# A change to a kernel

A Trainium2 kernel in Tile. Each change is traced through the code before it is run; then its result is given, and at the end why.

## The inputs

From the reference program:

~~~python
D_MODEL = 1024
BATCH = 1
SEQ = 512
DEPTH = 1
HEAD_DIM = 64
SB_HEADS = 8
DIL_PAIRS = ((128, 1), (512, 4), (2048, 16))
DIL_HEADS_PER_GROUP = 4
DIL_HEADS = DIL_HEADS_PER_GROUP * len(DIL_PAIRS)
SB_WIDTH = SB_HEADS * HEAD_DIM
DIL_WIDTH = DIL_HEADS * HEAD_DIM
DIL_OUT_WIDTH = DIL_HEADS_PER_GROUP * HEAD_DIM
IN_WIDTH = 3 * SB_WIDTH + 3 * DIL_WIDTH + 2 * D_MODEL
D_FF = ((8 * D_MODEL + 3 * 256 - 1) // (3 * 256)) * 256
Q_BLOCK = 128
RMS_EPS = 1e-6
ALIBI_MAX_BIAS = 8.0
SPLITS = tuple(int(c) for c in np.cumsum([SB_WIDTH, SB_WIDTH, SB_WIDTH, DIL_WIDTH, DIL_WIDTH, DIL_WIDTH, D_MODEL]))
kernel_name = "hybrid_stickbreak_dilated_gated"
_drawn_inputs = setup_inputs
def setup_inputs(seed: int = 0) -> dict:
    key = jax.random.key(seed)
    ks = jax.random.split(key, 11)
    f32 = jnp.float32
    def nrm(k, shape, fan_in):
        return jax.random.normal(k, shape, f32) * (fan_in ** -0.5)
    return {
        "x": jax.random.normal(ks[0], (BATCH, SEQ, D_MODEL), f32),
        "norm_mix_g": 1.0 + 0.01 * jax.random.normal(ks[1], (DEPTH, D_MODEL), f32),
        "w_in": nrm(ks[2], (DEPTH, D_MODEL, IN_WIDTH), D_MODEL),
        "w_sb_up": nrm(ks[3], (DEPTH, SB_WIDTH, D_MODEL), SB_WIDTH),
        "w_dil_up": nrm(ks[4], (DEPTH, DIL_OUT_WIDTH, D_MODEL), DIL_OUT_WIDTH),
        "w_out": nrm(ks[5], (DEPTH, D_MODEL, D_MODEL), D_MODEL),
        "norm_ffn_g": 1.0 + 0.01 * jax.random.normal(ks[6], (DEPTH, D_MODEL), f32),
        "w_ffn_in": nrm(ks[7], (DEPTH, D_MODEL, 2 * D_FF), D_MODEL),
        "w_ffn_out": nrm(ks[8], (DEPTH, D_FF, D_MODEL), D_FF),
        "norm_final_g": 1.0 + 0.01 * jax.random.normal(ks[9], (D_MODEL,), f32),
    }
def setup_inputs(seed=0):
    import zlib
    import numpy as np
    out = dict(_drawn_inputs(seed))
    spreads = {}
    factors = {'norm_mix_g': 8.0, 'norm_ffn_g': 7.821, 'norm_final_g': 5.701}
    for name, (base, spread) in spreads.items():
        noise = np.random.default_rng([zlib.crc32(name.encode()), seed]).standard_normal(out[name].shape)
        drawn = base * np.exp(spread * noise) if base else spread * noise
        out[name] = __import__('jax').numpy.asarray(drawn.astype(out[name].dtype))
    for name, factor in factors.items():
        out[name] = (out[name] * factor).astype(out[name].dtype)
    return out
~~~

## The kernel

This version passes the check below.

~~~python
import math
from contextlib import ExitStack, nullcontext
import concourse.bass as bass
import concourse.bass_isa as bass_isa
import concourse.tile as tile
from concourse import mybir
from concourse._compat import with_exitstack
from concourse.masks import make_identity
F32 = mybir.dt.float32
F32R = mybir.dt.float32r
BF16 = mybir.dt.bfloat16
AF = mybir.ActivationFunctionType
ALU = mybir.AluOpType
P = 128
S = 512
D = 1024
KD = D // P
DFF = 2816
KF = DFF // P
EPS = 1e-6
NEG = -(2.0 ** 100)
NOSYNC = mybir.DependencyInfo(mybir.DependencyClass.NoSync, mybir.DependencyReason.SCHED_ONLY)
BANKS = {"proj": 2, "att": 5, "o": 1}
RAW, NT, NR, NQ, NS = 3, 13, 8, 16, 8
@with_exitstack
def trunk_kernel(ctx, tc, xT, gains, w_in, w_up, w_o, w_f, w_d, bias, out):
    nc = tc.nc
    V, A, G, T = nc.vector, nc.scalar, nc.gpsimd, nc.tensor
    cp = ctx.enter_context(tc.tile_pool(name="cp", bufs=1))
    wp = ctx.enter_context(tc.tile_pool(name="wp", bufs=3))
    xp = ctx.enter_context(tc.tile_pool(name="xp", bufs=1))
    pp = ctx.enter_context(tc.tile_pool(name="pp", bufs=2, space=bass.MemoryType.PSUM))
    def bank(tag, name):
        return pp.tile([P, S], F32, tag=tag, name=name, bufs=BANKS[tag])
    warm = cp.tile([P, P], BF16)
    V.memset(warm, 0.0)
    pw = bank("o", "warm")
    for _ in range(9):
        T.matmul(pw, warm, warm.unsqueeze(1).to_broadcast([P, 4, P]), start=True, stop=True)
    A.preload_act_table_set("natural_log_exp_and_others")
    chunks = []
    def add_chunks(ap, n, per):
        for i in range(n):
            chunks.append((ap[i], per))
    add_chunks(w_in, 46, 1024)
    add_chunks(w_up, 8, 768)
    add_chunks(w_o, 8, 1024)
    add_chunks(w_f, 44, 1024)
    for f in range(KD):
        for o, n in ((0, 1024), (1024, 1024), (2048, 768)):
            chunks.append((w_d[f][:, o:o + n], n))
    raws, parts = {}, {}
    state = {"dma": 0, "split": 0}
    def dma_chunk(i):
        ap, n = chunks[i]
        r = wp.tile([P, 1024], F32, tag="raw", name=f"raw{i}", bufs=RAW)
        nc.sync.dma_start(out=r[:, :n], in_=ap)
        raws[i] = r
    def split_chunk(i):
        n = chunks[i][1]
        r = raws.pop(i)
        hi = wp.tile([P, 1024], F32R, tag="whi", name=f"whi{i}")
        lo = wp.tile([P, 1024], F32R, tag="wlo", name=f"wlo{i}")
        A.copy(hi[:, :n], r[:, :n])
        V.tensor_tensor(out=lo[:, :n], in0=r[:, :n], in1=hi[:, :n].bitcast(F32), op=ALU.subtract)
        parts[i] = (hi, lo)
    def weights(i, ahead=2):
        with tc.high_priority() if i > 4 else nullcontext():
            while state["split"] <= min(i + ahead, len(chunks) - 1):
                j = state["split"]
                while state["dma"] <= min(j + 2, len(chunks) - 1):
                    dma_chunk(state["dma"])
                    state["dma"] += 1
                split_chunk(j)
                state["split"] += 1
        return parts[i]
    def mm3(ps, shi, slo, mhi, mlo, first, last):
        T.matmul(ps, shi, mhi, start=first, stop=False)
        T.matmul(ps, shi, mlo, start=False, stop=False)
        T.matmul(ps, slo, mhi, start=False, stop=last)
    def split_to(hi, lo, src):
        A.copy(hi, src)
        V.tensor_tensor(out=lo, in0=src, in1=hi.bitcast(F32), op=ALU.subtract)
    xs, xh, xl = [], [], []
    sqp = ctx.enter_context(tc.tile_pool(name="sqp", bufs=2))
    gt = cp.tile([P, 24], F32)
    nc.gpsimd.dma_start(out=gt, in_=gains)
    def norm_split(k, x, gcol, hi, lo):
        g = gt[:, gcol + k:gcol + k + 1]
        i = A.mul(hi, x, g)
        V.scalar_tensor_tensor(out=lo, in0=x, scalar=g, in1=hi.bitcast(F32), op0=ALU.mult, op1=ALU.subtract)
        return i
    def norm_square(k, x, acc, name, after=None):
        sq = acc if k == 0 else sqp.tile([P, S], F32, tag="sq", name=f"sq{name}_{k}")
        i = A.activation(sq, x, AF.Square)
        if after is not None:
            tc.add_manual_dep(i.ins, after.ins.name, NOSYNC, reason="issue order")
        if k:
            G.tensor_tensor(out=acc, in0=acc, in1=sq, op=ALU.add)
    attp = tc.tile_pool(name="attp", bufs=1)
    ap_ = attp.__enter__()
    acc1 = cp.tile([P, S], F32, tag="acc", name="acc1")
    for i in range(2):
        raws[i] = wp.tile([P, 1024], F32, tag="raw", name=f"raw{i}", bufs=RAW)
        parts[i] = tuple(wp.tile([P, 1024], F32R, tag=f"w{t}", name=f"w{t}{i}") for t in ("hi", "lo"))
    state.update(dma=2, split=2)
    for k in range(KD):
        if k % 2 == 0:
            cs = slice(k * P, (k + 2) * P)
            for i in range(2):
                nc.sync.dma_start(out=raws[i][:, cs], in_=w_in[i][:, cs])
                if i == 0:
                    x = ap_.tile([P, S], F32, tag="t", name=f"x{k}", bufs=NT)
                    nc.sync.dma_start(out=x, in_=xT[k])
                    xs.append(x)
        else:
            x = ap_.tile([P, S], F32, tag="t", name=f"x{k}", bufs=NT)
            nc.sync.dma_start(out=x, in_=xT[k])
            xs.append(x)
    for k in range(KD):
        cs = slice(k * P, (k + 2) * P)
        if k % 2 == 0:
            split_to(parts[0][0][:, cs], parts[0][1][:, cs], raws[0][:, cs])
        hi = xp.tile([P, S], F32R, tag=f"xh{k}", name=f"xh{k}")
        lo = xp.tile([P, S], F32R, tag=f"xl{k}", name=f"xl{k}")
        last_split = norm_split(k, xs[k], 0, hi, lo)
        if k % 2 == 0:
            split_to(parts[1][0][:, cs], parts[1][1][:, cs], raws[1][:, cs])
        xh.append(hi)
        xl.append(lo)
    for k in range(KD):
        norm_square(k, xs[k], acc1, "1", last_split)
    ident = cp.tile([P, P], F32)
    make_identity(nc, ident)
    idb = cp.tile([P, P], BF16)
    V.tensor_copy(idb, ident)
    ones = cp.tile([P, P], F32)
    G.memset(ones, 1.0)
    mh = cp.tile([P, 8], F32)
    G.memset(mh, -0.5)
    tri0 = ap_.tile([P, S], F32, tag="t", name="tri0", bufs=NT)[:, :P]
    G.memset(tri0, -1.0)
    G.affine_select(out=tri0, in_=tri0, pattern=[[-1, P]], compare_op=ALU.is_ge, fill=0.0, base=0, channel_multiplier=1)
    tri = cp.tile([P, P], F32R)
    V.tensor_copy(tri, tri0)
    mask0 = ap_.tile([P, S], F32, tag="t", name="mask0", bufs=NT)[:, :2 * P].rearrange("p (a b) -> p a b", a=2)
    G.memset(mask0, NEG)
    G.affine_select(out=mask0, in_=mask0, pattern=[[0, 2], [-1, P]], compare_op=ALU.is_ge, fill=0.0, base=0, channel_multiplier=1)
    mask = cp.tile([P, 2, P], BF16)
    V.tensor_copy(mask, mask0)
    def blk(t, kind, c):
        if kind == 0:
            return t[:, c * P:(c + 1) * P]
        return t.rearrange("p (i c) -> p c i", c=4)[:, c, :]
    def row_factors(acc, sq, n, name):
        ps = bank("o" if name in "12" else "att", f"ss{name}")
        for t in (acc, sq):
            for j in range(n if t is not None else 0):
                T.matmul(ps[:, j:j + 1], blk(t, j // 4, j % 4), ones[:, 0:1], start=t is acc and j == 0,
                         stop=t is sq or sq is None, skip_group_check=True)
        ms = cp.tile([P, 8], F32, tag="ms", name=f"ms{name}")
        i = V.tensor_scalar(out=ms[:, :n], in0=ps[:, :n], scalar1=1.0 / D, scalar2=EPS, op0=ALU.mult, op1=ALU.add)
        r = cp.tile([P, 8], F32, tag="r", name=f"r{name}")
        G.tensor_tensor(out=r[:, :n], in0=ms[:, :n], in1=mh[:, :n], op=ALU.pow)
        return r, i
    def broadcast_rows(r, c0, n, name):
        dg = sqp.tile([P, S], F32, tag="sq", name=f"dg{name}")
        for c in range(n):
            d = dg[:, c * P:(c + 1) * P]
            if c % 2:
                A.mul(d, ident, r[:, c:c + 1])
            else:
                V.tensor_scalar_mul(d, ident, r[:, c:c + 1])
        ps = bank("o" if name in "12" else "att", f"rb{name}")
        T.matmul(ps[:, :n * P], ones, dg[:, :n * P], start=True, stop=True)
        return ps
    with tc.high_priority():
        r1, _ = row_factors(acc1, None, 8, "1")
        rbp = broadcast_rows(r1, 0, 4, "1")
        rb = cp.tile([P, S], F32, tag="rb", name="rb1")
        V.tensor_copy(rb, rbp)
    ci = [0]
    def next_weights(ahead=2):
        w = weights(ci[0], ahead)
        ci[0] += 1
        return w
    def product(ps, mh_, ml_, w, nk, first=True, last=True, k0=0):
        hi, lo = w
        for k in range(nk):
            cs = slice(k * P, (k + 1) * P)
            mm3(ps, hi[:, cs], lo[:, cs], mh_[k0 + k], ml_[k0 + k], first and k == 0, last and k == nk - 1)
    def proj_feature(name, scale=None, ps=None, blocks=False):
        if ps is None:
            ps = bank("proj", f"pj{name}")
            product(ps, xh, xl, next_weights(), KD)
        o = ap_.tile([P, S], F32, tag="qk", name=name, bufs=NQ)
        view = (lambda t, out=False: t.rearrange("p (c i) -> p i c" if out else "p (i c) -> p i c", c=4)) if blocks else (lambda t, out=False: t)
        with tc.high_priority():
            if scale is None:
                V.tensor_tensor(out=view(o, True), in0=view(ps), in1=view(rb), op=ALU.mult)
            else:
                V.scalar_tensor_tensor(out=view(o, True), in0=view(ps), scalar=scale, in1=view(rb), op0=ALU.mult, op1=ALU.mult)
        return o
    def proj_token(name, kind, wide):
        v = ap_.tile([P, 4, wide], F32, tag=name, name=name)
        nk = 1024 // wide
        if wide == 512:
            banks = [bank("att", f"pv{name}{c}") for c in range(4)]
            order = [(j, c) for j in range(KD // nk) for c in range(4)]
            w = {}
        else:
            w = {0: next_weights(), 1: next_weights(1)}
            order = [(j, c) for c in range(4) for j in range(KD // nk)]
            banks = {}
        for j, c in order:
            if j not in w:
                w[j] = next_weights()
            if c not in banks if wide != 512 else False:
                banks[c] = bank("proj", f"pv{name}{c}")
            ps = banks[c][:, :wide]
            whi, wlo = w[j]
            for i in range(nk):
                k = j * nk + i
                cs = slice(i * wide, (i + 1) * wide)
                mm3(ps, blk(xh[k], kind, c), blk(xl[k], kind, c), whi[:, cs], wlo[:, cs], k == 0, k == KD - 1)
            if j == KD // nk - 1:
                with tc.high_priority():
                    A.mul(v[:, c, :], ps, r1[:, 4 * kind + c:4 * kind + c + 1])
        return v
    def tt(name):
        return ap_.tile([P, S], F32, tag="t", name=name, bufs=NT)
    def rt(name):
        return ap_.tile([P, S], F32R, tag="rr", name=name, bufs=NR)
    def stack(name):
        return ap_.tile([P, S], F32R, tag="st", name=name, bufs=NS)
    o_hi, o_lo = [], []
    def split_out(name, src):
        if name[0] == "s":
            hi = ap_.tile([P, S], F32R, tag=f"oh{name}", name=f"oh{name}")
            lo = ap_.tile([P, S], F32R, tag=f"ol{name}", name=f"ol{name}")
        else:
            hi, lo = stack(f"oh{name}"), stack(f"ol{name}")
        split_to(hi, lo, src)
        o_hi.append(hi)
        o_lo.append(lo)
    def sb_pair(n, q, k, v, hb):
        hs = [slice(0, 64), slice(64, 128)]
        ks, qa, qb = [], [], []
        for h in range(2):
            ks.append(stack(f"ks{n}{h}"))
            qa.append(stack(f"qa{n}{h}"))
            qb.append(stack(f"qb{n}{h}"))
            A.copy(ks[h][hs[0]], k[hs[h]])
            V.tensor_tensor(out=ks[h][hs[1]], in0=k[hs[h]], in1=ks[h][hs[0]].bitcast(F32), op=ALU.subtract)
            for r in hs:
                A.copy(qa[h][r], q[hs[h]])
                V.tensor_tensor(out=qb[h][r], in0=q[hs[h]], in1=qa[h][r].bitcast(F32), op=ALU.subtract)
        def score(ps, o, h, a, start):
            ps = ps[:, o:o + S - a * P]
            if a < 3:
                T.matmul(ps, ks[h][:, a * P:(a + 1) * P], qa[h][:, a * P:], start=start, stop=False, skip_group_check=True)
                T.matmul(ps, ks[h][:, a * P:(a + 1) * P], qb[h][:, a * P:], start=False, stop=False, skip_group_check=True)
            else:
                T.matmul(ps, k[hs[h], a * P:], q[hs[h], a * P:], start=start, stop=False, skip_group_check=True)
        def scores(name, parts, masked):
            ps = bank("att", f"z{n}{name}")
            for i, (h, a, o) in enumerate(parts):
                score(ps, o, h, a, i == 0)
            T.matmul(ps.rearrange("p (a b) -> p a b", b=P)[:, masked, :], idb, mask[:, :len(parts)], start=False, stop=False, skip_group_check=True)
            return ps
        def breaks(name, ps):
            t = tt(f"t{n}{name}")
            A.activation(t, ps, AF.Abs)
            A.activation(t, t, AF.Exp, scale=-1.0)
            A.activation(t, t, AF.Ln, bias=1.0)
            V.scalar_tensor_tensor(out=t, in0=ps, scalar=0.0, in1=t, op0=ALU.max, op1=ALU.add)
            hi, lo = rt(f"h{n}{name}"), rt(f"l{n}{name}")
            split_to(hi, lo, t)
            T.matmul(ps, tri, hi, start=False, stop=False, skip_group_check=True)
            T.matmul(ps, tri, lo, start=False, stop=True, skip_group_check=True)
            return ps, t
        def total(name, t):
            r = tt(f"r{n}{name}")
            G.partition_all_reduce(r, t, P, bass_isa.ReduceOp.add)
            return r
        def later(ps, t, cs, r):
            V.tensor_tensor(out=t[:, cs], in0=ps[:, cs], in1=r, op=ALU.subtract)
            A.activation(t[:, cs], t[:, cs], AF.Exp)
        def plain(ps, t, cols):
            v = lambda y: y.rearrange("p (a b) -> p a b", b=P)[:, cols, :]
            A.activation(v(t), v(ps), AF.Exp)
        z13 = [scores(f"x{h}", [(h, 1, 0), (h, 3, 384)], slice(0, 4, 3)) for h in range(2)]
        z2 = scores("y", [(0, 2, 0), (1, 2, 256)], slice(0, 4, 2))
        b13 = [breaks(f"x{h}", z13[h]) for h in range(2)]
        b2 = breaks("y", z2)
        r13 = [total(f"x{h}", b13[h][1]) for h in range(2)]
        r2 = total("y", b2[1])
        plain(*b2, slice(0, 4, 2))
        for h in range(2):
            o = 256 * h
            later(*b2, slice(o + 128, o + 256), r13[h][:, 384:512])
            G.tensor_tensor(out=r2[:, o + 128:o + 256], in0=r2[:, o + 128:o + 256], in1=r13[h][:, 384:512], op=ALU.add)
            plain(*b13[h], slice(0, 4, 3))
            later(*b13[h], slice(128, 384), r2[:, o:o + 256])
            G.tensor_tensor(out=r13[h][:, 128:384], in0=r13[h][:, 128:384], in1=r2[:, o:o + 256], op=ALU.add)
        z0 = [scores(f"z{h}", [(h, 0, 0)], slice(0, 1)) for h in range(2)]
        b0 = [breaks(f"z{h}", z0[h]) for h in range(2)]
        for h in range(2):
            plain(*b0[h], slice(0, 1))
            later(*b0[h], slice(128, 512), r13[h][:, 0:384])
        po = bank("o", f"o{n}")
        for a in range(4):
            for h in range(2):
                if a == 0:
                    m = b0[h][1]
                elif a == 1:
                    m = b13[h][1][:, 0:384]
                elif a == 2:
                    m = b2[1][:, 256 * h:256 * h + 256]
                else:
                    m = b13[h][1][:, 384:512]
                c = (hb + h) * 64
                T.matmul(po[hs[h], a * P:], v[:, a, c:c + 64], m, start=a == 0, stop=a == 3, skip_group_check=True)
        split_out(f"s{n}", po)
    def by_token(t):
        return t.rearrange("p (c i) -> p i c", c=4)
    def by_block(t):
        return t.rearrange("p (i c) -> p i c", c=4)
    def dil_pair(n, q, k, v):
        hs = [slice(0, 64), slice(64, 128)]
        cb = [slice(c * P, (c + 1) * P) for c in range(4)]
        tl = [[], []]
        for g in range(4):
            ps = [bank("att", f"d{n}{h}{g}") for h in range(2)]
            gq = g % 3
            for c in range(1 if g == 3 else 0, 4):
                for h in range(2):
                    T.matmul(ps[h][:, cb[c]], k[gq][hs[h], cb[c - 1 if g == 3 else c]], q[gq][hs[h], cb[c]], start=True, stop=True)
            for h in range(2):
                t = tt(f"p{n}{h}{g}")
                c0 = 1 if g == 3 else 0
                vt = lambda y: y[:, c0 * P:].rearrange("p (c i) -> p c i", i=P)
                V.tensor_tensor(out=vt(t), in0=vt(ps[h]), in1=bt[:, 2 * n + h, g, :].unsqueeze(1).to_broadcast([P, 4 - c0, P]), op=ALU.add)
                tl[h].append(t)
        sums = []
        for h in range(2):
            t0, t1, t2, t3 = tl[h]
            m = tt(f"m{n}{h}")
            mb = tt(f"mb{n}{h}")
            V.tensor_tensor(out=mb, in0=t1, in1=t2, op=ALU.max)
            V.tensor_tensor(out=by_block(m), in0=by_block(t0), in1=by_token(mb), op=ALU.max)
            V.tensor_tensor(out=m[:, P:], in0=m[:, P:], in1=t3[:, P:], op=ALU.max)
            G.partition_all_reduce(mb, m, P, bass_isa.ReduceOp.max)
            for g, t in enumerate(tl[h]):
                if g in (1, 2):
                    V.tensor_tensor(out=by_token(t), in0=by_token(t), in1=by_block(mb), op=ALU.subtract)
                    A.activation(t, t, AF.Exp)
                else:
                    s = slice(P if g == 3 else 0, S)
                    V.tensor_tensor(out=t[:, s], in0=t[:, s], in1=mb[:, s], op=ALU.subtract)
                    A.activation(t[:, s], t[:, s], AF.Exp)
            G.tensor_tensor(out=m, in0=t1, in1=t2, op=ALU.add)
            G.tensor_tensor(out=by_block(mb), in0=by_block(t0), in1=by_token(m), op=ALU.add)
            G.tensor_tensor(out=mb[:, P:], in0=mb[:, P:], in1=t3[:, P:], op=ALU.add)
            sums.append(mb)
        pn = [bank("o", f"n{n}"), bank("att", f"nb{n}")]
        for g in (1, 2, 0, 3):
            o = pn[g in (1, 2)]
            for c in range(1 if g == 3 else 0, 4):
                for h in range(2):
                    cl = (2 * n + h) * 64
                    T.matmul(o[hs[h], cb[c]], v[g % 3][:, c - 1 if g == 3 else c, cl:cl + 64], tl[h][g][:, cb[c]],
                             start=g < 2 and c == 0, stop=g > 1 and c == 3, skip_group_check=True)
        pl = bank("att", f"dl{n}")
        for h in range(2):
            T.matmul(pl[hs[h]], ones[:, :64], sums[h], start=True, stop=True)
        rl = tt(f"rl{n}")
        nb = tt(f"ns{n}")
        A.copy(nb, pn[1])
        V.reciprocal(rl, pl)
        nt = tt(f"nt{n}")
        V.tensor_tensor(out=by_block(nt), in0=by_block(pn[0]), in1=by_token(nb), op=ALU.add)
        V.tensor_tensor(out=rl, in0=nt, in1=rl, op=ALU.mult)
        split_out(f"d{n}", rl)
    vs = None
    for n in range(4):
        first = [None, None]
        if n == 0:
            first = [bank("proj", f"first{i}") for i in range(2)]
            w = [next_weights(1 - i) for i in range(2)]
            for j in range(KD):
                for i in range(2):
                    cs = slice(j * P, (j + 1) * P)
                    mm3(first[i], w[i][0][:, cs], w[i][1][:, cs], xh[j], xl[j], j == 0, j == KD - 1)
        q = proj_feature(f"sq{n}", 0.125, first[0])
        k = proj_feature(f"sk{n}", None, first[1])
        if n == 0:
            vs = proj_token("vs", 0, 512)
        sb_pair(n, q, k, vs, 2 * n)
    bt = ap_.tile([P, 4, 512], F32, tag="vs", name="bt").rearrange("p a (b c) -> p a b c", b=4)
    nc.gpsimd.dma_start(out=bt.rearrange("p a b c -> p (a b c)"), in_=bias)
    qd, kd, vd = [], [], []
    for g in range(3):
        qd.append([proj_feature(f"dq{g}{i}", 0.125, blocks=g > 0) for i in range(2)])
        kd.append([proj_feature(f"dk{g}{i}", blocks=g > 0) for i in range(2)])
        if g == 0:
            vd.append(proj_token("vd0", 0, 256))
    v12 = proj_token("vd12", 1, 512)
    vd += [v12[:, :, 0:256], v12[:, :, 256:512]]
    for n in range(2):
        dil_pair(n, [t[n] for t in qd], [t[n] for t in kd], vd)
    gs, gd = [], []
    for f in range(KD):
        gs.append(proj_feature(f"gs{f}"))
        gd.append(proj_feature(f"gd{f}"))
    mhi, mlo = [], []
    for f in range(KD):
        whi, wlo = next_weights()
        p1 = bank("att", f"us{f}")
        product(p1, o_hi, o_lo, (whi, wlo), 4)
        p2 = bank("att", f"ud{f}")
        product(p2, o_hi, o_lo, (whi[:, 512:], wlo[:, 512:]), 2, k0=4)
        A.activation(gs[f], gs[f], AF.Sigmoid)
        A.activation(gd[f], gd[f], AF.Sigmoid)
        V.tensor_tensor(out=gs[f], in0=p1, in1=gs[f], op=ALU.mult)
        V.tensor_tensor(out=gd[f], in0=p2, in1=gd[f], op=ALU.mult)
        V.tensor_tensor(out=gs[f], in0=gs[f], in1=gd[f], op=ALU.add)
        hi = xp.tile([P, S], F32R, tag=f"xh{f}", name=f"mh{f}")
        lo = xp.tile([P, S], F32R, tag=f"xl{f}", name=f"ml{f}")
        split_to(hi, lo, gs[f])
        mhi.append(hi)
        mlo.append(lo)
    attp.__exit__(None, None, None)
    fp = ctx.enter_context(tc.tile_pool(name="fp", bufs=1))
    x2, uh, ul = [], [], []
    acc2 = cp.tile([P, S], F32, tag="acc", name="acc2")
    xall = fp.tile([P, KD, S], F32)
    for f in range(KD):
        x = xall[:, f, :]
        nc.gpsimd.dma_start(out=x, in_=xT[f])
        ps = bank("proj", f"po{f}")
        product(ps, mhi, mlo, next_weights(), KD)
        V.tensor_tensor(out=x, in0=ps, in1=x, op=ALU.add)
        hi = fp.tile([P, S], F32R, tag=f"uh{f}", name=f"uh{f}")
        lo = fp.tile([P, S], F32R, tag=f"ul{f}", name=f"ul{f}")
        norm_split(f, x, 8, hi, lo)
        norm_square(f, x, acc2, "2")
        x2.append(x)
        uh.append(hi)
        ul.append(lo)
    with tc.high_priority():
        r2, _ = row_factors(acc2, None, 4, "2")
        rbp2 = broadcast_rows(r2, 0, 4, "2")
        rb2 = cp.tile([P, S], F32, tag="rb", name="rb2")
        V.tensor_copy(rb2, rbp2)
    hh, hl = [], []
    for i in range(KF):
        pg = bank("att", f"pg{i}")
        product(pg, uh, ul, next_weights(), KD)
        pu = bank("att", f"pu{i}")
        product(pu, uh, ul, next_weights(), KD)
        a = fp.tile([P, S], F32, tag="fa", name=f"fa{i}", bufs=2)
        b = fp.tile([P, S], F32, tag="fb", name=f"fb{i}", bufs=2)
        V.tensor_tensor(out=a, in0=pg, in1=rb2, op=ALU.mult)
        A.activation(a, a, AF.Silu)
        V.tensor_tensor(out=b, in0=pu, in1=rb2, op=ALU.mult)
        V.tensor_tensor(out=a, in0=a, in1=b, op=ALU.mult)
        if i < KD:
            hi = xp.tile([P, S], F32R, tag=f"xh{i}", name=f"hh{i}")
            lo = xp.tile([P, S], F32R, tag=f"xl{i}", name=f"hl{i}")
        else:
            hi = fp.tile([P, S], F32R, tag=f"hh{i}", name=f"hh{i}")
            lo = fp.tile([P, S], F32R, tag=f"hl{i}", name=f"hl{i}")
        split_to(hi, lo, a)
        hh.append(hi)
        hl.append(lo)
    acc3 = cp.tile([P, S], F32, tag="acc", name="acc3")
    def finish_block(f, ps, cs):
        x = x2[f][:, cs]
        added = V.tensor_tensor(out=x, in0=ps[:, cs], in1=x, op=ALU.add)
        if f < KD - 1:
            sq = acc3 if f == 0 else sqp.tile([P, S], F32, tag="sq", name=f"sq3_{f}")
            A.activation(sq, x, AF.Square)
            if f:
                G.tensor_tensor(out=acc3, in0=acc3, in1=sq, op=ALU.add)
        else:
            A.activation(lsq[:, cs], x, AF.Square)
        A.mul(x, x, gt[:, 16 + f:17 + f])
        return added
    for f in range(KD - 1):
        ps = bank("proj", f"pd{f}")
        for j, nk in ((0, 8), (8, 8), (16, 6)):
            product(ps, hh, hl, next_weights(), nk, j == 0, j == 16, k0=j)
        finish_block(f, ps, slice(0, S))
    ws = [next_weights(2 - j) for j in range(3)]
    lsq = sqp.tile([P, S], F32, tag="sq", name="lsq")
    hs = S // 2
    def scale_rows(cs, rb3, rs3, parts, after=()):
        for i, (eng, f, n) in enumerate(parts):
            y = xall[:, f:f + n, cs]
            if eng is G:
                for j in range(n):
                    G.tensor_tensor(out=y[:, j], in0=y[:, j], in1=rs3, op=ALU.mult)
                continue
            op = V.tensor_tensor(out=y, in0=y, in1=rb3[:, :hs].unsqueeze(1).to_broadcast([P, n, hs]), op=ALU.mult)
            if after:
                tc.add_manual_dep(op.ins, after[min(i // 2, len(after) - 1)].ins.name, NOSYNC, reason="issue order")
        for _, f, n in parts:
            nc.sync.dma_start(out=out[f:f + n, :, cs].rearrange("f p t -> p f t"), in_=xall[:, f:f + n, cs])
    pending = None
    for half in range(2):
        cs = slice(half * hs, (half + 1) * hs)
        ps = bank("proj", f"pd7{half}")
        for w, j, nk in zip(ws, (0, 8, 16), (8, 8, 6)):
            product(ps[:, cs], [t[:, cs] for t in hh], [t[:, cs] for t in hl], w, nk, j == 0, j == 16, k0=j)
        added = finish_block(KD - 1, ps, cs)
        if half:
            pw = bank("proj", "warm2")
            for _ in range(4):
                T.matmul(pw, warm, warm.unsqueeze(1).to_broadcast([P, 4, P]), start=True, stop=True)
        r3, ms3 = row_factors(acc3[:, cs], lsq[:, cs], 2, f"3{half}")
        rb3 = broadcast_rows(r3, 0, 2, f"3{half}")
        rs3 = sqp.tile([P, S], F32, tag="sq", name=f"rs3{half}")[:, :hs]
        A.copy(rs3, rb3[:, :hs])
        if half:
            scale_rows(*pending, [(V, 0, 2), (V, 2, 2), (V, 4, 2), (G, 6, 2)], after=(added, ms3))
            scale_rows(cs, rb3, rs3, [(V, 0, 1), (V, 1, 2), (V, 3, 2), (G, 6, 2), (V, 5, 1)])
        pending = (cs, rb3, rs3)
def _layout(inputs, np):
    def feature(w, cols):
        k = w.shape[0] // P
        return w[:, cols].reshape(k, P, P).transpose(1, 0, 2).reshape(P, k * P)
    def token(w, wide):
        n = D * wide // (P * 1024)
        return list(w.reshape(n, D // (P * n), P, wide).transpose(0, 2, 1, 3).reshape(n, P, 1024))
    def fb(c0, i):
        return slice(c0 + i * P, c0 + (i + 1) * P)
    w = inputs["w_in"][0]
    ch = []
    for n in range(4):
        ch.append(feature(w, fb(0, n)))
        ch.append(feature(w, fb(512, n)))
        if n == 0:
            ch += token(w[:, 1024:1536], 512)
    for g in range(3):
        ch += [feature(w, fb(1536, 2 * g + i)) for i in range(2)]
        ch += [feature(w, fb(2304, 2 * g + i)) for i in range(2)]
        if g == 0:
            ch += token(w[:, 3072:3328], 256)
    ch += token(w[:, 3328:3840], 512)
    for f in range(KD):
        ch.append(feature(w, fb(3840, f)))
        ch.append(feature(w, fb(4864, f)))
    wf, wd = inputs["w_ffn_in"][0], inputs["w_ffn_out"][0]
    fch = []
    for i in range(KF):
        fch.append(feature(wf, fb(0, i)))
        fch.append(feature(wf, fb(DFF, i)))
    up = [np.concatenate([feature(inputs["w_sb_up"][0], fb(0, f)), feature(inputs["w_dil_up"][0], fb(0, f))], axis=1) for f in range(KD)]
    gains = [inputs[n].reshape(KD, P).transpose(1, 0) for n in ("norm_mix_g", "norm_ffn_g", "norm_final_g")]
    return {
        "in_xT_dram": inputs["x"][0].transpose(1, 0).reshape(KD, P, S),
        "in_gains_dram": np.concatenate(gains, axis=1),
        "in_w_in_dram": np.stack(ch),
        "in_w_up_dram": np.stack(up),
        "in_w_out_dram": np.stack([feature(inputs["w_out"][0], fb(0, f)) for f in range(KD)]),
        "in_w_ffn_in_dram": np.stack(fch),
        "in_w_ffn_out_dram": np.stack([feature(wd, fb(0, f)) for f in range(KD)]),
    }
def _alibi(np):
    slopes = np.exp2(-8.0 * np.arange(1, 13, dtype=np.float32) / np.float32(12)).astype(np.float32)
    kk, qq = np.arange(P)[:, None], np.arange(P)[None, :]
    t = np.zeros((P, 4, 4, P), np.float32)
    for h in range(4):
        same = (kk % 4) == (qq % 4)
        cases = [
            (slopes[h], qq - kk, qq >= kk, 1),
            (slopes[4 + h], qq - kk, qq >= kk, 4),
            (slopes[8 + h], qq // 4 - kk // 4, same & (qq >= kk), 16),
            (slopes[h], P + qq - kk, kk >= qq, 1),
        ]
        for g, (sl, dist, ok, dil) in enumerate(cases):
            t[:, h, g, :] = np.where(ok, -(sl * (dist * dil).astype(np.float32)), np.float32(-1e30))
    return t.reshape(P, 16 * P)
def kernel(**inputs):
    import numpy as np
    import concourse.bacc as bacc
    from concourse.bass_utils import run_bass_kernel_spmd
    inputs = {n: np.asarray(a) for n, a in inputs.items()}
    arrays = {n: np.ascontiguousarray(a) for n, a in _layout(inputs, np).items()}
    arrays["in_bias_dram"] = _alibi(np)
    nc = bacc.Bacc("TRN2", target_bir_lowering=False, num_devices=1)
    args = [nc.dram_tensor(n, a.shape, mybir.dt.from_np(a.dtype), kind="ExternalInput").ap() for n, a in arrays.items()]
    args.append(nc.dram_tensor("out_0_dram", (KD, P, S), F32, kind="ExternalOutput").ap())
    with tile.TileContext(nc, schedule_with_timeline_sim=True) as tc:
        trunk_kernel(tc, *args)
    r = run_bass_kernel_spmd(nc, [arrays], core_ids=[0])
    got = r.results[0]["out_0_dram"]
    return np.ascontiguousarray(got.reshape(D, S).transpose(1, 0)).reshape(1, S, D)
~~~

## The check

Each version is built for the chip and then run in the instruction-level simulator with its race detector on. The run must end, and the outputs must be finite and agree with the reference within bounds. A version can fail by a data race, a semaphore race, a deadlock, NaN or inf, wrong values, a read of memory that it has not written, or a refusal by the build. The simulator fills memory that was never written with NaN and refuses most reads of bytes that still belong to an earlier tile. Tile gives a tile its slot at its first write; tiles of one tag take their slots in the order in which the code first writes them, while other ready work may be reordered; a deadlock over slots is found when the kernel is built.

## Change 1, to the kernel above

~~~diff
--- before.py
+++ after.py
@@ -21,7 +21,7 @@
 NEG = -(2.0 ** 100)
 NOSYNC = mybir.DependencyInfo(mybir.DependencyClass.NoSync, mybir.DependencyReason.SCHED_ONLY)
 BANKS = {"proj": 2, "att": 5, "o": 1}
-RAW, NT, NR, NQ, NS = 3, 13, 8, 16, 8
+RAW, NT, NR, NQ, NS = 3, 14, 10, 16, 4
 @with_exitstack
 def trunk_kernel(ctx, tc, xT, gains, w_in, w_up, w_o, w_f, w_d, bias, out):
     nc = tc.nc
@@ -143,6 +143,8 @@
     G.affine_select(out=tri0, in_=tri0, pattern=[[-1, P]], compare_op=ALU.is_ge, fill=0.0, base=0, channel_multiplier=1)
     tri = cp.tile([P, P], F32R)
     V.tensor_copy(tri, tri0)
+    less = cp.tile([P, P], F32R)
+    V.tensor_scalar_mul(less, ones, -1.0)
     mask0 = ap_.tile([P, S], F32, tag="t", name="mask0", bufs=NT)[:, :2 * P].rearrange("p (a b) -> p a b", a=2)
     G.memset(mask0, NEG)
     G.affine_select(out=mask0, in_=mask0, pattern=[[0, 2], [-1, P]], compare_op=ALU.is_ge, fill=0.0, base=0, channel_multiplier=1)
@@ -245,82 +247,64 @@
         o_lo.append(lo)
     def sb_pair(n, q, k, v, hb):
         hs = [slice(0, 64), slice(64, 128)]
-        ks, qa, qb = [], [], []
-        for h in range(2):
-            ks.append(stack(f"ks{n}{h}"))
-            qa.append(stack(f"qa{n}{h}"))
-            qb.append(stack(f"qb{n}{h}"))
-            A.copy(ks[h][hs[0]], k[hs[h]])
-            V.tensor_tensor(out=ks[h][hs[1]], in0=k[hs[h]], in1=ks[h][hs[0]].bitcast(F32), op=ALU.subtract)
-            for r in hs:
-                A.copy(qa[h][r], q[hs[h]])
-                V.tensor_tensor(out=qb[h][r], in0=q[hs[h]], in1=qa[h][r].bitcast(F32), op=ALU.subtract)
-        def score(ps, o, h, a, start):
-            ps = ps[:, o:o + S - a * P]
-            if a < 3:
-                T.matmul(ps, ks[h][:, a * P:(a + 1) * P], qa[h][:, a * P:], start=start, stop=False, skip_group_check=True)
-                T.matmul(ps, ks[h][:, a * P:(a + 1) * P], qb[h][:, a * P:], start=False, stop=False, skip_group_check=True)
-            else:
-                T.matmul(ps, k[hs[h], a * P:], q[hs[h], a * P:], start=start, stop=False, skip_group_check=True)
-        def scores(name, parts, masked):
-            ps = bank("att", f"z{n}{name}")
-            for i, (h, a, o) in enumerate(parts):
-                score(ps, o, h, a, i == 0)
-            T.matmul(ps.rearrange("p (a b) -> p a b", b=P)[:, masked, :], idb, mask[:, :len(parts)], start=False, stop=False, skip_group_check=True)
-            return ps
+        def scores(name, blocks):
+            ps = [bank("att", f"z{name}{n}{h}") for h in range(2)]
+            o = 0
+            for i, a in enumerate(blocks):
+                for h in range(2):
+                    T.matmul(ps[h][:, o:o + S - a * P], k[hs[h], a * P:(a + 1) * P], q[hs[h], a * P:], start=i == 0, stop=False, skip_group_check=True)
+                o += S - a * P
+            for h in range(2):
+                cols = slice(0, 4, 3) if len(blocks) > 1 else slice(0, 1)
+                T.matmul(ps[h].rearrange("p (a b) -> p a b", b=P)[:, cols, :], idb, mask[:, :len(blocks)], start=False, stop=False, skip_group_check=True)
+            return [p[:, :o] for p in ps]
         def breaks(name, ps):
-            t = tt(f"t{n}{name}")
+            w = ps.shape[-1]
+            t = tt(f"t{n}{name}")[:, :w]
             A.activation(t, ps, AF.Abs)
             A.activation(t, t, AF.Exp, scale=-1.0)
             A.activation(t, t, AF.Ln, bias=1.0)
             V.scalar_tensor_tensor(out=t, in0=ps, scalar=0.0, in1=t, op0=ALU.max, op1=ALU.add)
-            hi, lo = rt(f"h{n}{name}"), rt(f"l{n}{name}")
+            hi, lo = rt(f"h{n}{name}")[:, :w], rt(f"l{n}{name}")[:, :w]
             split_to(hi, lo, t)
-            T.matmul(ps, tri, hi, start=False, stop=False, skip_group_check=True)
-            T.matmul(ps, tri, lo, start=False, stop=True, skip_group_check=True)
-            return ps, t
-        def total(name, t):
-            r = tt(f"r{n}{name}")
-            G.partition_all_reduce(r, t, P, bass_isa.ReduceOp.add)
-            return r
-        def later(ps, t, cs, r):
-            V.tensor_tensor(out=t[:, cs], in0=ps[:, cs], in1=r, op=ALU.subtract)
-            A.activation(t[:, cs], t[:, cs], AF.Exp)
-        def plain(ps, t, cols):
-            v = lambda y: y.rearrange("p (a b) -> p a b", b=P)[:, cols, :]
-            A.activation(v(t), v(ps), AF.Exp)
-        z13 = [scores(f"x{h}", [(h, 1, 0), (h, 3, 384)], slice(0, 4, 3)) for h in range(2)]
-        z2 = scores("y", [(0, 2, 0), (1, 2, 256)], slice(0, 4, 2))
-        b13 = [breaks(f"x{h}", z13[h]) for h in range(2)]
-        b2 = breaks("y", z2)
-        r13 = [total(f"x{h}", b13[h][1]) for h in range(2)]
-        r2 = total("y", b2[1])
-        plain(*b2, slice(0, 4, 2))
+            return t, (hi, lo)
+        def take(ps, w, parts, cs, last=False):
+            for i, t in enumerate(parts):
+                T.matmul(ps, w, t[:, cs], start=False, stop=last and i == 1, skip_group_check=True)
+        own = slice(None)
+        zx = scores("x", (1, 3))
+        zy = scores("y", (2,))
+        bx = [breaks(f"x{h}", zx[h]) for h in range(2)]
+        by = [breaks(f"y{h}", zy[h]) for h in range(2)]
         for h in range(2):
-            o = 256 * h
-            later(*b2, slice(o + 128, o + 256), r13[h][:, 384:512])
-            G.tensor_tensor(out=r2[:, o + 128:o + 256], in0=r2[:, o + 128:o + 256], in1=r13[h][:, 384:512], op=ALU.add)
-            plain(*b13[h], slice(0, 4, 3))
-            later(*b13[h], slice(128, 384), r2[:, o:o + 256])
-            G.tensor_tensor(out=r13[h][:, 128:384], in0=r13[h][:, 128:384], in1=r2[:, o:o + 256], op=ALU.add)
-        z0 = [scores(f"z{h}", [(h, 0, 0)], slice(0, 1)) for h in range(2)]
-        b0 = [breaks(f"z{h}", z0[h]) for h in range(2)]
+            take(zy[h], tri, by[h][1], own)
+            take(zy[h][:, 128:256], less, bx[h][1], slice(384, 512), True)
+            A.activation(by[h][0], zy[h], AF.Exp)
+            take(zx[h], tri, bx[h][1], own)
+            take(zx[h][:, 256:384], less, bx[h][1], slice(384, 512))
+            take(zx[h][:, 128:384], less, by[h][1], own, True)
+            A.activation(bx[h][0], zx[h], AF.Exp)
+        zz = scores("z", (0,))
+        bz = [breaks(f"z{h}", zz[h]) for h in range(2)]
         for h in range(2):
-            plain(*b0[h], slice(0, 1))
-            later(*b0[h], slice(128, 512), r13[h][:, 0:384])
+            take(zz[h], tri, bz[h][1], own)
+            take(zz[h][:, 128:512], less, bx[h][1], slice(0, 384))
+            take(zz[h][:, 256:512], less, by[h][1], own)
+            take(zz[h][:, 384:512], less, bx[h][1], slice(384, 512), True)
+            A.activation(bz[h][0], zz[h], AF.Exp)
         po = bank("o", f"o{n}")
-        for a in range(4):
+        for a in (3, 2, 1, 0):
             for h in range(2):
                 if a == 0:
-                    m = b0[h][1]
+                    m = bz[h][0]
                 elif a == 1:
-                    m = b13[h][1][:, 0:384]
+                    m = bx[h][0][:, 0:384]
                 elif a == 2:
-                    m = b2[1][:, 256 * h:256 * h + 256]
+                    m = by[h][0]
                 else:
-                    m = b13[h][1][:, 384:512]
+                    m = bx[h][0][:, 384:512]
                 c = (hb + h) * 64
-                T.matmul(po[hs[h], a * P:], v[:, a, c:c + 64], m, start=a == 0, stop=a == 3, skip_group_check=True)
+                T.matmul(po[hs[h], a * P:], v[:, a, c:c + 64], m, start=a == 3, stop=a == 0, skip_group_check=True)
         split_out(f"s{n}", po)
     def by_token(t):
         return t.rearrange("p (c i) -> p i c", c=4)
~~~

### Trace

**Step 1. Hunks in order.**
- Constants: `NT` goes 13 to 14 (tag "t"), `NR` 8 to 10 (tag "rr"), `NS` 8 to 4 (tag "st").
- `less`: a new F32R [128,128] tile in `cp`, written from `ones` times -1.
- `sb_pair`: the `ks`/`qa`/`qb` stacks go. Scores become direct F32 matmuls of `k` and `q`, with two banks per block group.
- `breaks` returns `t, (hi, lo)` and no longer issues the `tri` matmuls.
- `take` replaces `total`/`later`: sums over later key blocks are now matmuls with `less` into the score banks.
- The `po` loop runs a = 3, 2, 1, 0, with start at 3 and stop at 0.

**Step 2. Is `less` legal and filled?** `G.memset(ones, 1.0)` stands above `V.tensor_scalar_mul(less, ones, -1.0)`. Both tiles are in SBUF, VectorE takes a scalar immediate, and -1 is exact in F32R. Every element is written before the first `take`.

**Step 3. Are four "st" slots enough?** `stack` is now called only in `split_out` for names not starting with "s": `ohd0`, `old0`, `ohd1`, `old1`. All four stay live until the `w_up` products, and there are four slots. No fifth tile ever asks for one, so the count is exact and no wait arises.

**Step 4. Space.**
- `cp`: 256+96+2048+512+256+512+32+512+512(`less`)+512+32+32+2048 = 7360.
- `wp` 36864, `xp` 32768, `sqp` 4096; running total 81088.
- `attp`: t 28672, qk 32768, rr 20480, st 8192, vs 8192, vd0 4096, vd12 8192, oh/ol 16384; together 126976.
- The earlier version needed one more 2048-byte tile in `attp` and 512 fewer bytes in `cp`, so the peak fell by 1536. After `attp` closes, `fp` holds 114688, giving 195776. Both phases fit.

**Step 5. Score indices.** `scores("x", (1, 3))`: a=1 writes cols 0:384 of `ps[h]` with start, then a=3 writes 384:512 without start. The Trainium skill's PSUM page says the first-matmul flag clears written bits over the whole 2 KiB bank in the quadrants written; M is 128, so all four quadrants clear and cols 384:512 are overwritten rather than added. The mask columns `slice(0, 4, 3)` are blocks 0 and 3, the two diagonal blocks, against `mask[:, :2]`. For "y", 0:256 is written and the mask hits block 0; for "z", 0:512 and block 0. The returned slices are 512, 256 and 512 wide, so no unwritten column is read.

**Step 6. Do row tiles collide in one bank?** `k[hs[0]]` and `k[hs[1]]` start at partitions 0 and 64, hence different row tiles, but they write `ps[0]` and `ps[1]`, two separate tiles and so two banks. The `idb` matmul that follows in each bank uses all 128 rows, overlapping the row group before it. No pair of disjoint row tiles meets in one of these PSUM tiles.

**Step 7. Softplus and `take` arithmetic.** Bank x holds key block 1 for queries 128..511 in cols 0:384, and block 3 for queries 384..511 in cols 384:512. Bank y holds block 2 for queries 256..511.
- `zy[:, 128:256]` is queries 384..511 and subtracts `bx` cols 384:512, block 3. Correct, 128 wide each.
- `zx[:, 256:384]` is queries 384..511, minus block 3; `zx[:, 128:384]` is queries 256..511, minus `by` over 256 columns.
- `zz[:, 128:512]` minus `bx` 0:384, `zz[:, 256:512]` minus `by` 256, `zz[:, 384:512]` minus `bx` 384:512.

Each block loses every later key block once. `tri` is -1 where the contraction row is at or past the output row, so the own term is included. In masked cells the softplus is max(-2^100, 0) + Ln(1) = 0, which adds nothing, and the final Exp gives 0.

**Step 8. Is a sum source destroyed early?** `A.activation(by[h][0], zy[h], AF.Exp)` overwrites `t`, and the z step still needs block 2's softplus. The matmuls read `by[h][1]`, the separate `hi`/`lo` tiles, which nothing rewrites. `lo` is computed from `t` before that Exp, and Tile tracks this write after read.

**Step 9. Do ten "rr" slots deadlock?** One pair asks for twelve: bx 4, by 4, bz 4, and bx and by are read until the z takes. Slots 1 to 8 hold bx0, bx1, by0, by1; bz0 takes 9 and 10. `bz1` hi then needs a free slot. The takes on `zz[0]` read only `tri`, `less`, `bz[0]`, `bx[0]` and `by[0]`, none of which depends on `bz1`. They are ready work and may be scheduled while the copy for `bz1` waits; once done, `bx[0]` and `by[0]` release four slots. Under a rotating choice the slot wanted is that of `bx[0]` hi, released by the same takes. For the next pair, `bx0` finds slots once the z1 takes end, and those never wait on the next pair.

**Step 10. Five "att" banks.** zx0, zx1, zy0, zy1 and zz0 fill five; zz1 is the sixth. It waits for the Exp of `zy[0]`, which needs only bx0 and by0, so the wait is met without any z work. At n = 0 the four `pvvs` banks are released by their `A.mul` evacuations. For "t", six tiles per pair meet fourteen slots; `dil_pair` asks for fifteen, but `m0` is finished before the last ones are needed.

**Step 11. `po` in reverse.** a=3 starts on cols 384:512 of `po[hs[h]]`, clearing the whole bank in that head's two quadrants. a=2 writes 256:512: bits clear at 256:384, so overwrite, and set at 384:512, so add. a=1 and a=0 extend this to 0:512. The heads occupy different quadrants, so the second start leaves the first's bits alone. Operand widths are 128, 256, 384, 512, matching `po[:, a*P:]`. `split_out` reads all 512 columns, all written.

**Step 12. Reads without stop, engine conflicts.** Abs reads a bank after `stop=False`; the PSUM page allows a synchronised read in mid-group, and bits persist for the following `take`. In `zy`, cols 0:128 never see a stop flag, which that page says has no effect. ACT reads and PE writes to one bank are ordered by Tile. F32R meets F32R in `take`, and F32 meets F32 in scores and `po`.

**Step 13. Weighing.** No fault was found. Precision does not worsen plainly: scores are now full F32, and sums use hi plus lo. The riskiest new access is the first write of `bz[1]`'s `hi` with all ten "rr" slots taken, closed by `take(zz[h], tri, bz[h][1], own)` and its successors at h = 0, which need nothing from `bz[1]`. The expectation is a pass.

Verdict before the run: it passes the check (chance of passing: 88 in 100).

### Result

The version passed the check. It also gave the right result on a Trainium2 chip.

## Why change 1 passed

A near version failed with a data race:

~~~text
PsumBankConflict: PSUM bank conflict (core 0): PE WRITE(zy0_435) and the earlier PE WRITE(zy0_435) both use PSUM bank 4, partitions 0-31, and nothing orders them: the earlier instruction is PE instruction #172 and engine PE is only synchronized with PE instructions through #159. PSUM collision: two Tensor Engine matmuls from different row tiles (stationary operands at SBUF partitions 0 and 64, tiling mode 64x128) write the same PSUM bank quadrant (partitions 0-127 and 0-127) without ordering. The PE array runs different row tiles of one tiling mode concurrently; on trn2 this is NRT error 1004 (PSUM_COLLISION) at 4 or more fp32 columns per matmul and silently wrong sums at 1-2 columns.
[cut]
~~~

From that version to this one (the hunks that bear on the fault; one other is left out):

~~~diff
--- before.py
+++ after.py
@@ -248,21 +248,23 @@
     def sb_pair(n, q, k, v, hb):
         hs = [slice(0, 64), slice(64, 128)]
-        zx = [bank("att", f"zx{n}{h}") for h in range(2)]
-        zy = bank("att", f"zy{n}")
-        def place(h, a):
-            if a == 2:
-                return zy[:, 256 * h:256 * h + 256]
-            return zx[h][:, 0:384] if a == 1 else zx[h][:, 384:512]
-        def score(ps, h, a, start):
-            T.matmul(ps, k[hs[h], a * P:(a + 1) * P], q[hs[h], a * P:], start=start, stop=False, skip_group_check=True)
-        def masked(ps, blocks, m):
-            T.matmul(ps.rearrange("p (a b) -> p a b", b=P)[:, blocks, :], idb, mask[:, :m], start=False, stop=False, skip_group_check=True)
+        def scores(name, blocks):
+            ps = [bank("att", f"z{name}{n}{h}") for h in range(2)]
+            o = 0
+            for i, a in enumerate(blocks):
+                for h in range(2):
+                    T.matmul(ps[h][:, o:o + S - a * P], k[hs[h], a * P:(a + 1) * P], q[hs[h], a * P:], start=i == 0, stop=False, skip_group_check=True)
+                o += S - a * P
+            for h in range(2):
+                cols = slice(0, 4, 3) if len(blocks) > 1 else slice(0, 1)
+                T.matmul(ps[h].rearrange("p (a b) -> p a b", b=P)[:, cols, :], idb, mask[:, :len(blocks)], start=False, stop=False, skip_group_check=True)
+            return [p[:, :o] for p in ps]
         def breaks(name, ps):
-            t = tt(f"t{n}{name}")
+            w = ps.shape[-1]
+            t = tt(f"t{n}{name}")[:, :w]
             A.activation(t, ps, AF.Abs)
             A.activation(t, t, AF.Exp, scale=-1.0)
             A.activation(t, t, AF.Ln, bias=1.0)
             V.scalar_tensor_tensor(out=t, in0=ps, scalar=0.0, in1=t, op0=ALU.max, op1=ALU.add)
-            hi, lo = rt(f"h{n}{name}"), rt(f"l{n}{name}")
+            hi, lo = rt(f"h{n}{name}")[:, :w], rt(f"l{n}{name}")[:, :w]
             split_to(hi, lo, t)
             return t, (hi, lo)
@@ -270,34 +272,23 @@
             for i, t in enumerate(parts):
                 T.matmul(ps, w, t[:, cs], start=False, stop=last and i == 1, skip_group_check=True)
-        for h, a, start in ((0, 2, True), (1, 1, True), (0, 1, True), (1, 3, False), (0, 3, False)):
-            score(place(h, a), h, a, start)
+        own = slice(None)
+        zx = scores("x", (1, 3))
+        zy = scores("y", (2,))
+        bx = [breaks(f"x{h}", zx[h]) for h in range(2)]
+        by = [breaks(f"y{h}", zy[h]) for h in range(2)]
         for h in range(2):
-            masked(zx[h], slice(0, 4, 3), 2)
-        zz = [bank("att", f"zz{n}{h}") for h in range(2)]
-        score(zy[:, 256:], 1, 2, False)
+            take(zy[h], tri, by[h][1], own)
+            take(zy[h][:, 128:256], less, bx[h][1], slice(384, 512), True)
+            A.activation(by[h][0], zy[h], AF.Exp)
+            take(zx[h], tri, bx[h][1], own)
+            take(zx[h][:, 256:384], less, bx[h][1], slice(384, 512))
+            take(zx[h][:, 128:384], less, by[h][1], own, True)
+            A.activation(bx[h][0], zx[h], AF.Exp)
+        zz = scores("z", (0,))
+        bz = [breaks(f"z{h}", zz[h]) for h in range(2)]
         for h in range(2):
-            score(zz[h], h, 0, True)
-        masked(zy, slice(0, 4, 2), 2)
-        for h in range(2):
-            masked(zz[h], slice(0, 1), 1)
-        bx = [breaks(f"x{h}", zx[h]) for h in range(2)]
-        by = breaks("y", zy)
-        bz = [breaks(f"z{h}", zz[h]) for h in range(2)]
-        full = slice(0, S)
-        for h in range(2):
-            take(zx[h], tri, bx[h][1], full)
-        take(zy, tri, by[1], full)
-        for h in range(2):
-            o = 256 * h
-            take(zy[:, o + 128:o + 256], less, bx[h][1], slice(384, 512), h == 1)
-            take(zx[h][:, 256:384], less, bx[h][1], slice(384, 512))
-            take(zx[h][:, 128:384], less, by[1], slice(o, o + 256), True)
-        A.activation(by[0], zy, AF.Exp)
-        for h in range(2):
-            A.activation(bx[h][0], zx[h], AF.Exp)
-        for h in range(2):
-            take(zz[h], tri, bz[h][1], full)
+            take(zz[h], tri, bz[h][1], own)
             take(zz[h][:, 128:512], less, bx[h][1], slice(0, 384))
-            take(zz[h][:, 256:512], less, by[1], slice(256 * h, 256 * h + 256))
+            take(zz[h][:, 256:512], less, by[h][1], own)
             take(zz[h][:, 384:512], less, bx[h][1], slice(384, 512), True)
             A.activation(bz[h][0], zz[h], AF.Exp)
~~~

The easiest place to break was the score matmuls. Head 0 contracts over `k[hs[0]]`, partitions 0 to 63, and head 1 over partitions 64 to 127. These are two row tiles of the PE array.

The PSUM page says different row tiles may not access one bank at the same time and leaves the ordering to software. The page on automated handling says two TensorE instructions get only queue order, which does not suffice across row tiles. The message applies that rule.

Here `ps = [bank("att", f"z{name}{n}{h}") for h in range(2)]` gives each head its own bank in groups x, y and z. Both scores of an x bank therefore come from the same row tile. The later `idb`, `tri` and `less` matmuls contract over all 128 partitions.

The near version had one `zy` for both heads. Its loop wrote `(0, 2, True)` into columns 0:256, and `score(zy[:, 256:], 1, 2, False)` wrote the other half later. The message names two writes of `zy0_435` with stationary operands at partitions 0 and 64; these two are the only half-partition writes to `zy`, so it is this pair. Its code places other matmuls between them, yet the message reports nothing ordering them. Disjoint columns do not help, because the conflict is per bank and quadrant. No chip run of that version is shown; for four or more fp32 columns the message gives NRT error 1004.

The trace in hindsight. The forecast was right. Step 6 decided it: it asked whether two row tiles meet in one bank and closed that with the separate `ps[0]` and `ps[1]`. Step 4's sum recounts to 81088 + 126976 = 208064, leaving about 4,800 bytes. Step 9's twelve "rr" requests against ten slots and step 10's six banks against five also recount. The result settles both slot doubts, since the build found no deadlock. For the precision remark of step 13, asserted without a bound, it shows only that the outputs stay within the bounds of the check. Step 13 ranked the "rr" reuse as riskiest; the near run points to the banks of step 6.

To carry over. When a change feeds matmuls from half-partition operands, list for each PSUM bank the start partitions of every stationary operand that writes it. Two disjoint row tiles of one tiling mode that write the same PSUM bank quadrant need a real ordering between them, and neither separate columns nor other matmuls written between them in the code sufficed in the near version.
